# A change to a kernel

A Trainium2 kernel in Tile. Each change is traced through the code before it is run; then its result is given, and at the end why.

## The inputs

From the reference program:

~~~python
D_MODEL = 2048
BATCH = 1
SEQ = 512
DEPTH = 1
DEC_BATCH = 8
DEC_SEQ = 16
PAST_LEN = 256
CHUNK = 64
MIX_WIDTH = D_MODEL
CONV_WIDTH = MIX_WIDTH // 2
CONV_KERNEL = 31
CONV_STATE = CONV_KERNEL - 1
HG_WIDTH = MIX_WIDTH - CONV_WIDTH
HG_HEAD_DIM = 128
HG_HEADS = HG_WIDTH // HG_HEAD_DIM
HG_BLOCK = CHUNK // 4
D_FF = ((8 * D_MODEL + 767) // 768) * 256
IN_COLS = 2 * CONV_WIDTH + 4 * HG_WIDTH
SPLITS = [CONV_WIDTH, 2 * CONV_WIDTH, 2 * CONV_WIDTH + HG_WIDTH,
          2 * CONV_WIDTH + 2 * HG_WIDTH, 2 * CONV_WIDTH + 3 * HG_WIDTH]
ALPHA = (2.0 * DEPTH) ** 0.25
BETA = (8.0 * DEPTH) ** -0.25
LN_EPS = 1e-5
kernel_name = "hymba_conformer_hgrn2_stream_step"
_first_inputs = setup_inputs
_narrow_inputs = setup_inputs
~~~

The reference program's inputs, by name, type and shape:

~~~text
x_prompt: float32 [1, 512, 2048]
x_sample: float32 [8, 16, 2048]
cache_conv: float32 [1, 8, 30, 1024]
state_hgrn: float32 [1, 8, 8, 128, 128]
w_in: float32 [1, 2048, 6144]
b_in: float32 [1, 6144]
w_dw: float32 [1, 31, 1024]
b_dw: float32 [1, 1024]
conv_norm_g: float32 [1, 1024]
conv_norm_b: float32 [1, 1024]
hg_lower_bounds: float32 [2, 1024]
hg_norm_g: float32 [1, 128]
w_out: float32 [1, 2048, 2048]
ln1_g: float32 [1, 2048]
ln1_b: float32 [1, 2048]
w_gate: float32 [1, 2048, 5632]
w_up: float32 [1, 2048, 5632]
w_down: float32 [1, 5632, 2048]
ln2_g: float32 [1, 2048]
ln2_b: float32 [1, 2048]
~~~

## The kernel

This version passes the check below. Parts that the changes do not touch are left out, as marked.

~~~python
from collections import deque
from contextlib import ExitStack
import numpy as np
import concourse.bass as bass
import concourse.tile as tile
from concourse import mybir
from concourse._compat import with_exitstack
F32 = mybir.dt.float32
F32R = mybir.dt.float32r
U8 = mybir.dt.uint8
AF = mybir.ActivationFunctionType
ALU = mybir.AluOpType
AX = mybir.AxisListType
PSUM = bass.MemoryType.PSUM
P = 128
D = 2048
KD = D // P
NTOK = 640
TH = NTOK // 2
SEQ = 512
NB = 8
LB = 16
CW = 1024
CT = CW // P
TAPS = 31
HIST = TAPS - 1
# ... lines 27 to 36 stand in the diff
DEFER = 4
NORM_AT = 6
PRODUCTS = ((1, 2), (6, 7), (5, 3), (4,))
STORED = ((4,), (6, 7), (5, 3))
BUDGET = 2.5
SHARE = 0.8
SPARE = 1.8
MIXERS = "c0 c1 h0 c2 h1 c3 c4 h2 c5 h3 c6 c7 h4 h5 h6 h7".split()
LEVELS = (2, 4, 8, 16, 32, 64)
C_BIN = 0
C_WDW = C_BIN + 48
C_BDW = C_WDW + CT * TAPS
C_CNG = C_BDW + CT
# ... lines 50 to 58 left out
M_ONES = M_ID + P
# ... lines 60 to 63 left out
def kernel_body(ctx, tc, xT, cacheT, s_in, w_in, w_out, w_last, w_gate, w_up, w_down,
                               params, consts, masks, yT, conv_p, hg_p, conv_s, hg_s):
    nc = tc.nc
    vec, act, pool, pe = nc.vector, nc.scalar, nc.gpsimd, nc.tensor
    cp = ctx.enter_context(tc.tile_pool(name="cp", bufs=1))
    wp = ctx.enter_context(tc.tile_pool(name="wp", bufs=3))
    xp = ctx.enter_context(tc.tile_pool(name="xp", bufs=1))
    tp = ctx.enter_context(tc.tile_pool(name="tp", bufs=4))
    sp = ctx.enter_context(tc.tile_pool(name="sp", bufs=2))
    dp = ctx.enter_context(tc.tile_pool(name="dp", bufs=1, space=bass.MemoryType.DRAM))
    pg = ctx.enter_context(tc.tile_pool(name="pg", bufs=2, space=PSUM))
    ph = ctx.enter_context(tc.tile_pool(name="ph", bufs=2, space=PSUM))
    def psg():
        return pg.tile([P, 2, 512], F32, tag="g", name="psg")
    def psd():
        return ph.tile([P, 2, 512], F32, tag="h", name="psd")
    def psh():
        return ph.tile([P, 1024], F32, tag="h", name="psh")
    def tmp(shape=(P, NTOK)):
        return tp.tile(list(shape), F32, tag="tmp", name="tmp")
    ctx.enter_context(tc.manual_schedule(engines={mybir.EngineType.PE, mybir.EngineType.DVE, mybir.EngineType.Activation}))
    mixer = ExitStack()
    hp = mixer.enter_context(tc.tile_pool(name="hp", bufs=1))
# ... lines 87 to 92 left out
    ones = con[:, M_ONES:M_ONES + P]
    pairs = con[:, M_PAIRS:M_PAIRS + P]
    smask = con[:, M_STREAM:M_STREAM + NB]
    eps = cp.tile([P, 1], F32, name="eps")
    vec.memset(eps, EPS)
    warm = cp.tile([P, 1], F32, name="warm")
    def load_constants():
        nc.sync.dma_start(par, params)
        nc.sync.dma_start(con, consts)
        mraw = hp.tile([P, len(LEVELS), P // 2], F32, tag="s0", name="mraw")
        nc.sync.dma_start(mraw, masks)
        pool.tensor_copy(msk, mraw)
    lanes = []
    fillers = deque()
    credit = [0.0]
    def tick(budget=BUDGET):
        credit[0] = min(credit[0], 0.0) + budget
        for g in list(lanes):
            try:
                credit[0] -= next(g)
# ... lines 113 to 119 stand in the diff
        except StopIteration:
            fillers.popleft()
            return 0.0
    def finish(g):
        for _ in g:
            pass
    def part(src, hi, lo, lows=None):
        act.copy(hi, src)
        low = lambda: vec.tensor_tensor(lo, src, hi.bitcast(F32), op=ALU.subtract)
        lows.append(low) if lows is not None else low()
    def columns(w, n=4):
        hi, lo = w
        return [(hi[:, P * q:P * (q + 1)], lo[:, P * q:P * (q + 1)]) for q in range(n)]
    feed = deque()
    sources = deque()
    ready = deque()
    lows = deque()
    rings = deque([wp] * 3)
    def take(ahead=None):
        if ahead is None:
            ahead = len(rings) - 1
        while (feed or sources) and len(ready) <= ahead:
            if not sources:
                sources.append(feed.popleft()())
            src = sources.popleft()
            n = src.shape[-1]
            hi, lo = (rings[0].tile([P, 512], F32R, tag=tag, name=tag, bufs=3 if rings[0] is wp else 1)[:, :n]
                      for tag in ("hi", "lo"))
            rings.rotate(-1)
            part(src, hi, lo, lows)
            if feed:
                sources.append(feed.popleft()())
            ready.append(columns((hi, lo), n // P))
        while len(lows) > len(ready) - 1:
            lows.popleft()()
        return ready.popleft()
    def settle():
        while lows:
# ... lines 158 to 182 stand in the diff
            pe.matmul(ps, w[0], xl, start=False, stop=False)
        for ps, (xh, xl) in zip(out, x):
            pe.matmul(ps, w[1], xh, start=False, stop=stop)
    def gemm(xs, out, done, each=None):
        for u in range(4):
            ws = take()
            for q in range(4):
                kt = 4 * u + q
                mac(out, ws[q], xs[kt], kt == 0, kt == KD - 1)
            tick()
            settle()
            if u == 3:
                credit[0] -= done() or 0.0
            if each:
                each(u)
    xs = {}
    def load_x(kt):
        t = tmp()
        with tc.high_priority(offset=5000):
            nc.sync.dma_start(t, xT[:, kt])
        xs[kt] = [split(kt, h, t[:, TH * h:TH * (h + 1)]) for h in range(2)]
    def first_pair(outs):
        load_x(0)
        for u in range(4):
            ws = []
            for i, out in enumerate(outs):
                ws.append(take(0 if u == 0 else 1 if u < 3 else None))
                if u == 0 and i == 0:
                    continue
                for kt in range(4 * u, 4 * u + 4):
                    if kt + 1 < KD and kt + 1 not in xs:
                        load_x(kt + 1)
                    for j in range(2) if u == 0 else (i,):
                        mac(outs[j], ws[j][kt % 4], xs[kt], kt == 0, kt == KD - 1)
# ... lines 217 to 220 left out
        settle()
    lbt = cp.tile([P, 5 * HEADS], F32, name="lbt")
    lm, e0, e1, lb, oml = (lbt[:, HEADS * i:HEADS * (i + 1)] for i in range(5))
    def lower_bounds():
        l0, l1 = par[:, C_LB:C_LB + HEADS], par[:, C_LB + HEADS:C_LB + 2 * HEADS]
        vec.tensor_tensor(lm, l0, l1, op=ALU.max)
        vec.tensor_tensor(e0, l0, lm, op=ALU.subtract)
        vec.tensor_tensor(e1, l1, lm, op=ALU.subtract)
        act.activation(e0, e0, AF.Exp)
        act.activation(e1, e1, AF.Exp)
        vec.tensor_tensor(e1, e0, e1, op=ALU.add)
        vec.reciprocal(e1, e1)
        vec.tensor_tensor(lb, e0, e1, op=ALU.mult)
        vec.tensor_scalar(oml, lb, -1.0, 1.0, op0=ALU.mult, op1=ALU.add)
    def log_rsqrt(dst, v):
        act.activation(dst, v, AF.Ln)
        yield 0.0
        act.activation(dst, dst, AF.Exp, scale=-0.5)
    def newton(dst, v, scr):
        vec.tensor_tensor(scr, dst, dst, op=ALU.mult)
        vec.scalar_tensor_tensor(scr, scr, -0.5, v, op0=ALU.mult, op1=ALU.mult)
        vec.scalar_tensor_tensor(dst, scr, 1.5, dst, op0=ALU.add, op1=ALU.mult)
    def both(ps):
# ... lines 244 to 249 stand in the diff
            mixed[i // 2, "pair"] = xp.tile([P, 2, NTOK], F32, tag=f"mx{i // 2}", name="mx")
        mixed[i] = mixed[i // 2, "pair"][:, i % 2]
        return mixed[i]
    def conv_tile(c):
        pb = psg()
        pa = psh().rearrange("p (h n) -> p h n", h=2) if c == 0 else psg()
        cv = new_mixed(c)
        u = hp.tile([P, HIST + SEQ], F32, tag="u", name="u", bufs=2)
        us = hp.tile([P, NB, HIST + LB], F32, tag="us", name="us", bufs=2)
        pool.memset(u[:, :HIST], 0.0)
        hist = tmp((P, NB, HIST))
        pool.dma_start(hist, cacheT[c])
        pool.tensor_copy(us[:, :, :HIST], hist)
        def streams(ap):
            return ap.rearrange("p (b l) -> p b l", b=NB)
        def gate():
            act.activation(by_half(cv), both(pb), AF.Sigmoid, bias=col(C_BIN + CT + c))
        def glu():
            for out, a, g in ((u[:, HIST:HIST + TH], pa[:, 0, :TH], cv[:, :TH]),
                              (u[:, HIST + TH:], pa[:, 1, :SEQ - TH], cv[:, TH:SEQ]),
                              (us[:, :, HIST:], streams(pa[:, 1, SEQ - TH:TH]), streams(cv[:, SEQ:]))):
                vec.scalar_tensor_tensor(out, a, col(C_BIN + c), g, op0=ALU.add, op1=ALU.mult)
            st = tmp((P, HIST * (NB + 1)))
# ... lines 273 to 276 left out
            fillers.append(conv_taps(c, u, us))
# ... lines 278 to 287 left out
    def conv_taps(c, u, us):
# ... lines 289 to 291 left out
        for j in range(TAPS):
            for y, x in ((yp, u[:, j:j + SEQ]), (ys, us[:, :, j:j + LB])):
                if j == 0:
                    vec.tensor_scalar(y, x, col(w0), col(C_BDW + c), op0=ALU.mult, op1=ALU.add)
                else:
                    vec.scalar_tensor_tensor(y, x, col(w0 + j), y, op0=ALU.mult, op1=ALU.add)
            yield 0.93
        conv_sum(c)
        taps_done[0] += 1
        yield 0.7
    csum = sp.tile([P, NTOK], F32, tag="sums", name="csum")
    def conv_sum(c):
        if c == 1:
            vec.tensor_tensor(csum, mixed[0], mixed[1], op=ALU.add)
        elif c > 1:
            vec.tensor_tensor(csum, csum, mixed[c], op=ALU.add)
    def mean_of(t, out, n):
        for i in range(0, n, TH):
            j = i // TH
            pe.matmul(out[:, 512 * j:512 * j + TH], ones, t[:, i:i + TH], start=True, stop=True)
    def conv_norm():
        yield 0.0
        mean = psh()
        mean_of(csum, mean, NTOK)
        mv, *spare = [sp.tile([P, NTOK], F32, tag=tag, name="cn") for tag in ("xr", "xr", "sums")]
        act.activation(by_half(mv), by_half_ps(mean), AF.Copy, scale=float(D // CW))
        yield 0.0
# ... lines 319 to 328 left out
        var = psh()
        mean_of(csum, var, NTOK)
        rs, (v, sc) = csum, spare
        act.activation(by_half(v), by_half_ps(var), AF.Identity, bias=eps, scale=float(D // CW))
# ... lines 333 to 351 left out
        act.activation(by_half(sg), both(ps), AF.Sigmoid, bias=bias)
        vec.scalar_tensor_tensor(by_half(dst), both(ps), bias, by_half(sg), op0=ALU.add, op1=ALU.mult)
    def wide(tag):
        return sp.tile([P, NTOK], F32, tag=tag, name=tag, bufs=1)
# ... lines 356 to 359 left out
    def transposed(src, dst=None):
        ps = psh()
# ... lines 362 to 366 left out
    def head(h, each=None):
# ... lines 368 to 399 left out
    def recurrence(h, f, k, q, s0, late):
# ... lines 401 to 403 left out
        ps = psh()
# ... lines 405 to 414 left out
        for two in range(2):
# ... lines 416 to 425 left out
        vt, kt = wide("a6"), wide("a5")
        for i, m in enumerate(LEVELS):
# ... lines 428 to 445 left out
            t2 = tt[:, off:off + nb]
# ... lines 447 to 467 left out
        for c in range(1, 4):
            vec.scalar_tensor_tensor(st[:, c], st[:, c - 1], t128[:, c:c + 1], blk(pk, c),
                                     op0=ALU.mult, op1=ALU.add)
        pool.dma_start(hg_p[h], st[:, 3])
        for g in range(2):
            pe.matmul(pks[:, 512 * g:512 * (g + 1)], blk(kt, 4), vms[g], start=True, stop=True)
        yield -1.4
# ... lines 475 to 481 left out
        for b in range(NB):
            vec.scalar_tensor_tensor(s0[:, b], s0[:, b], t16[:, 32 + b:33 + b], blk(pks, b),
                                     op0=ALU.mult, op1=ALU.add)
        pool.dma_start(hg_s[:, h].rearrange("b k v -> k b v"), s0)
        sq = tmp()
        act.activation(sq, po[:, :NTOK], AF.Square)
        yield -1.5
        sm = hp.tile([P, 3, 5], F32, tag="sm", name="sm", bufs=2)
        ms, rs, sc = sm[:, 0], sm[:, 1], sm[:, 2]
        vec.tensor_reduce(ms, chunks(sq, 5), AX.X, ALU.add)
        vec.tensor_scalar(ms, ms, 1.0 / P, EPS, op0=ALU.mult, op1=ALU.add)
        act.activation(rs, ms, AF.Sqrt)
        yield 0.8
        vec.reciprocal(rs, rs)
        newton(rs, ms, sc)
        on = tmp()
        vec.tensor_tensor(chunks(on, 5), chunks(po, 5), rs.unsqueeze(2).to_broadcast([P, 5, P]), op=ALU.mult)
        yield 1.2
        pt = transposed(on)
        mx = new_mixed(CT + h)
        vec.scalar_tensor_tensor(mx, pt[:, :NTOK], col(C_NG), late["g"], op0=ALU.mult, op1=ALU.mult)
        yield 0.3
# ... lines 504 to 506 left out
    ms = {kt: [None, None] for kt in range(KD)}
    def split_mixed(kt, h):
        ms[kt][h] = split(kt, h, mixed[kt][:, TH * h:TH * (h + 1)])
    def split_early(u):
        for kt in range(4 * u, min(4 * u + 4, KD - 1)):
            split_mixed(kt, 0)
        if u == 0:
            raw = wp.tile([P, 1024], F32, tag="raw", name="raw")
            nc.sync.dma_start(raw[:, :DEFER * P], w_last)
            last_w.extend(hp.tile([P, HIST + SEQ], F32R, tag="u", name="wl", bufs=2) for _ in range(2))
            part(raw[:, :DEFER * P], *(t[:, :DEFER * P] for t in last_w))
    last_w = []
    def split_second():
        for kt in range(KD - 1):
            split_mixed(kt, 1)
            yield 0.8
    for u in range(4):
        feed_weights(*(w_in[n][:, u // 2, 512 * (u % 2):512 * (u % 2 + 1)] for n in (0, CT)), offset=5000)
    for job in MIXERS[1:]:
        i = int(job[1])
        tiles = (CT + i, i) if job[0] == "c" else [2 * CT + HEADS * g + i for g in (1, 0, 2, 3)]
        for n in tiles:
            for u in range(2):
                feed_weights(w_in[n][:, u])
    for h in range(2):
        for n in range(KD):
            for u in range(2):
                feed_weights(w_out[n][:, u, :1024 - P * (u == 1 and h == 0 and n < DEFER)])
    products = [((w_gate, w_up)[i % 2][i // 2], i < EARLY) for i in range(2 * QUADS)]
    for wq, _ in products[:EARLY]:
        for s in range(2):
            feed_weights(wq[s, 0, :, :512], wq[s, 1, :, :512])
    conv_tile(0)
    for job in MIXERS[1:]:
        i = int(job[1])
        if job[0] == "h":
            if i == NORM_AT:
                while fillers:
                    fill()
                lanes.append(conv_norm())
            head(i, split_early if i == HEADS - 1 else None)
            continue
        while taps_done[0] < i - 1:
            fill()
        conv_tile(i)
    fillers.append(split_second())
    res = {}
    hs = {kt: [None, None] for kt in range(KD)}
    def half(t, h):
        return t[:, TH * h:TH * (h + 1)]
    def res_pair(p, h):
        return res[p][:, :, TH * h:TH * (h + 1)]
    def pair_tmp():
        return tmp((P, 2, TH))
    def accumulate(sums, t, first):
        if first:
            vec.tensor_copy(sums, t)
        else:
            vec.tensor_tensor(sums, sums, t, op=ALU.add)
    def project(h, sums):
# ... lines 567 to 569 left out
        for p in range(KD // 2):
            ps = psg()
            xr = sp.tile([P, 2, TH], F32, tag="xr", name="xr")
            pool.dma_start(xr, xT[:, 2 * p:2 * p + 2, TH * h:TH * (h + 1)])
            wait = h == 0 and 2 * p < DEFER
            for j in range(2):
                kt = 0
                while kt < KD - wait:
                    for w in take():
                        mac([ps[:, j, :TH]], w, [ms[kt][h]], kt == 0, kt == KD - 1)
                        kt += 1
                    if kt in (8, KD - wait):
                        tick(SPARE)
                    settle()
            pend.append((p, ps, xr))
            if wait and 2 * p + 2 < DEFER:
                continue
            if wait:
                while lanes:
                    tick(SPARE)
                split_mixed(KD - 1, 0)
                split_mixed(KD - 1, 1)
                for p2, ps2, _ in pend:
                    for j in range(2):
                        mac([ps2[:, j, :TH]], wl[2 * p2 + j], [ms[KD - 1][h]], False, True)
                while fillers:
                    fill()
            for p2, ps2, xr2 in pend:
                if h == 0:
                    res[p2] = xp.tile([P, 2, NTOK], F32, tag=f"mx{p2}", name="res")
                r = res_pair(p2, h)
                vec.scalar_tensor_tensor(r, xr2, ALPHA, ps2[:, :, :TH], op0=ALU.mult, op1=ALU.add)
                accumulate(sums, r, p2 == 0)
            pend = []
    def mean_pair(sums, out):
        for j in range(2):
            pe.matmul(out, ones, sums[:, j], start=j == 0, stop=j == 1)
    def across(t):
        return t.unsqueeze(1).to_broadcast([P, 2, TH])
    h_d = [dp.tile([P, 2, NTOK], F32, name=f"h_d{p}") for p in range(KD // 2)]
    PAIRS = [0, 4, 1, 5, 2, 6, 3, 7]
    def norm1(h, sums):
        yield 0.0
        mean = psh()
        mean_pair(sums, mean[:, :TH])
        squares = deque()
        pairs = [res_pair(p, h) for p in PAIRS]
        step = 1 + h
# ... lines 618 to 628 left out
        var = psh()
        mean_pair(sums, var[:, :TH])
        t = pair_tmp()
        rs, (v, sc) = sums[:, 0], (t[:, 0], t[:, 1])
# ... lines 633 to 637 left out
        lows = deque()
# ... lines 639 to 652 left out
        if h == 0:
            for i, p in enumerate(PAIRS):
                r = res_pair(p, h)
                cost = 0.7 + run()
# ... lines 657 to 681 left out
    def pair_sums():
        return sp.tile([P, 2, TH], F32, tag="sums", name="sums")
    for h in range(2):
        sums = pair_sums()
# ... lines 686 to 688 left out
    gp = ctx.enter_context(tc.tile_pool(name="gp", bufs=5))
    rings.append(gp)
    KH = KD // 2
    b11, b21 = [hs[k][0] for k in range(KH)], [hs[KH + k][0] for k in range(KH)]
    t1, t2, t3, t4 = [], [], [], []
    def combine(k):
        lower, upper = res[k // 2][:, k % 2], res[k // 2 + KH // 2][:, k % 2]
# ... lines 696 to 711 left out
    later = deque()
    def follow(budget=SHARE):
        while later and budget > 0:
            cost, f = later.popleft()
            f()
            budget -= cost
# ... lines 718 to 723 left out
    def early(store):
        ps = psg()
        for s in range(2):
            product(ps[:, 0, :TH], b11, s)
            product(ps[:, 1, :TH], b21, s)
            if s == 0:
                tick()
        t = pair_sums()
        def first():
            act.copy(t[:, 0], ps[:, 0, :TH])
        def second():
            vec.tensor_tensor(t[:, 1], t[:, 0], ps[:, 1, :TH], op=ALU.add)
            pool.dma_start(store, t)
        later.extend([(SHARE, first), (0.4, second)])
        tick()
    def feed_quad(wq, stored):
        for s in range(2):
            a, mixes = {}, {}
            def mix(x, y, op):
                t = gp.tile([P, 512], F32, tag="S", name="S")
# ... lines 744 to 749 left out
                            t = wp.tile([P, 1024], F32, tag="raw", name="raw")
# ... lines 751 to 753 left out
            def s1(name, mixes=mixes, raw=raw):
                mixes[1] = mix(raw("21"), raw("22"), ALU.add)
                return raw(name)
            def s2(mixes=mixes, raw=raw):
                mixes[2] = mix(mixes[1], raw("11"), ALU.subtract)
                return mixes[2]
            forms = {
# ... lines 761 to 763 left out
                7: lambda raw=raw: mix(raw("11"), raw("21"), ALU.subtract),
                5: lambda mixes=mixes: mixes[1],
                3: lambda raw=raw, mixes=mixes: mix(raw("12"), mixes[2], ALU.subtract),
                4: (lambda s1=s1: s1("22")) if stored else lambda raw=raw: raw("22"),
            }
            for i in sum(STORED if stored else PRODUCTS, ()):
                feed.append(forms[i])
    banks = [psg, psd]
    def quad(stored, c11, c12, c21, c22, upper, lower):
        groups = PRODUCTS if stored is None else STORED
        bank = {}
        for group in groups:
            banks.reverse()
            ps = banks[0]()
            bank.update((i, ps[:, n, :TH]) for n, i in enumerate(group))
        operand = {1: b11, 2: b21, 3: b22, 4: t4, 5: t1, 6: t2, 7: t3}
        u, u2 = pair_sums(), pair_sums()
        p1 = u[:, 0]
        def add(out, x, i, op=ALU.add):
            return 0.4, lambda: vec.tensor_tensor(out, x, bank[i], op=op)
        sums = {
            2: [(0.0, lambda: act.copy(p1, bank[1])), add(c11, p1, 2)],
            7: [add(u[:, 1], p1, 6), add(u2[:, 0], u[:, 1], 7)],
            3: [add(c22, u2[:, 0], 5), add(u2[:, 1], u[:, 1], 5), add(c12, u2[:, 1], 3), (0.7, upper)],
        }
        sums.setdefault(4 if stored is None else 7, []).append(add(c21, u2[:, 0], 4, ALU.subtract))
        if stored is not None:
            pool.dma_start(p1, stored[:, 0])
            pool.dma_start(c11, stored[:, 1])
        for s in range(2):
            for i in sum(groups, ()):
# ... lines 795 to 813 stand in the diff
        def silu(e):
            sg = tmp()
            act.activation(sg, g[e], AF.Sigmoid)
            later.append((0.7, lambda: vec.tensor_tensor(g[e], g[e], sg, op=ALU.mult)))
        quad(stored[0], half(g[0], 0), half(g[0], 1), half(g[1], 0), half(g[1], 1),
             lambda: silu(0), lambda: silu(1))
# ... lines 820 to 839 stand in the diff
    while lanes:
        tick()
# ... lines 842 to 913 stand in the diff
        act.copy(m, stat[:, 0, :TH])
        vec.scalar_tensor_tensor(sc, m, -1.0, m, op0=ALU.mult, op1=ALU.mult)
        vec.tensor_tensor(v, sc, stat[:, 1, :TH], op=ALU.add)
        vec.tensor_scalar(v, v, 0.0, EPS, op0=ALU.max, op1=ALU.add)
        yield from log_rsqrt(rs, v)
        mine = (0, 2, 3, 5, 6, 7)
        if h == 0:
            yield 0.0
        else:
            for p in (1, 4):
                centred(p, h, pool, m)
            for p in mine[:3]:
                centred(p, h, vec, m)
        newton(rs, v, sc)
        if h == 0:
            for p in range(KD // 2 + 1):
                if p < KD // 2:
                    centred(p, h, vec, m)
                    normed(p, h, vec, rs)
                if p:
                    scaled(p - 1, h)
                yield 1.4
            return
        for p in (1, 4):
            normed(p, h, pool, rs)
        for i, p in enumerate(mine):
            if i + 3 < len(mine):
                centred(mine[i + 3], h, vec, m)
            normed(p, h, vec, rs)
            scaled(p, h, vec if p in (5, 7) else None)
            if p in (2, 5):
                scaled(p - 1, h)
    def centred(p, h, eng, m):
        r = res_pair(p, h)
        eng.tensor_tensor(r, r, across(m), op=ALU.subtract)
    def normed(p, h, eng, rs):
        r = res_pair(p, h)
        eng.tensor_tensor(r, r, across(rs), op=ALU.mult)
    def scaled(p, h, second=None):
        r = res_pair(p, h)
        for j in range(2):
            n = 2 * p + j
            g, b = col(C_L2G + n), col(C_L2B + n)
            if j and second is not None:
                second.tensor_scalar(r[:, j], r[:, j], g, b, op0=ALU.mult, op1=ALU.add)
# ... lines 959 to 999 stand in the diff
    f = lambda a: np.ascontiguousarray(a)
    x = np.concatenate([inp["x_prompt"].reshape(SEQ, D), inp["x_sample"].reshape(NB * LB, D)], axis=0)
    def tiles(w):
        n = w.shape[1] // P
        return f(w.reshape(2, 8, P, n, P).transpose(3, 2, 0, 1, 4).reshape(n, P, 2, 1024))
    def quads(w):
        return f(w.reshape(2, 2, 4, P, QUADS, 2, P).transpose(4, 1, 0, 3, 5, 2, 6).reshape(QUADS, 2, 2, P, 1024))
    def cols(v):
        return v.reshape(-1, P).T
    wd = inp["w_dw"][0].reshape(TAPS, CT, P).transpose(2, 1, 0).reshape(P, CT * TAPS)
    params = np.concatenate([
        cols(inp["b_in"][0]), wd, cols(inp["b_dw"][0]), cols(inp["conv_norm_g"][0]), cols(inp["conv_norm_b"][0]),
        cols(inp["hg_lower_bounds"]), cols(inp["hg_norm_g"][0]), cols(inp["ln1_g"][0]), cols(inp["ln1_b"][0]),
# ... lines 1013 to 1023 left out
    for j, m in enumerate(LEVELS):
        t = i.reshape(-1, 2, m)[:, 1].reshape(1, -1)
        msk[:, j] = (i[:, None] // (2 * m) == t // (2 * m)) & ((i[:, None] // m) % 2 == 0)
    return {
        "xT": f(x.reshape(NTOK, KD, P).transpose(2, 1, 0)),
# ... lines 1029 to 1035 left out
        "w_down": f(inp["w_down"][0].reshape(FT, P, KD, P).transpose(2, 1, 0, 3).reshape(KD, P, FT * P)),
# ... lines 1037 to 1040 left out
_OUTS = [("yT", (KD, P, NTOK)), ("conv_p", (CT, P, HIST)), ("hg_p", (HEADS, P, P)),
         ("conv_s", (CT, P, NB * HIST)), ("hg_s", (NB, HEADS, P, P))]
def kernel(**inputs):
    import concourse.bacc as bacc
    from concourse.bass_utils import run_bass_kernel_spmd
    arrays = _layout({k: np.asarray(v) for k, v in inputs.items()})
    nc = bacc.Bacc("TRN2", target_bir_lowering=False, num_devices=1)
    args = [nc.dram_tensor(n, a.shape, mybir.dt.from_np(a.dtype), kind="ExternalInput").ap()
            for n, a in arrays.items()]
    args += [nc.dram_tensor("o_" + n, s, F32, kind="ExternalOutput").ap() for n, s in _OUTS]
# ... lines 1051 to 1053 left out
    y, cvp, hgp, cvs, hgs = (np.asarray(r.results[0]["o_" + n]) for n, _ in _OUTS)
    y = y.reshape(D, NTOK).T
# ... lines 1056 to 1061 left out
~~~

## The check

Each version is built for the chip and then run in the instruction-level simulator with its race detector on. The run must end, and the outputs must be finite and agree with the reference within bounds. A version can fail by a data race, a semaphore race, a deadlock, NaN or inf, wrong values, a read of memory that it has not written, or a refusal by the build. The simulator fills memory that was never written with NaN and refuses most reads of bytes that still belong to an earlier tile. Tile gives a tile its slot at its first write; tiles of one tag take their slots in the order in which the code first writes them, while other ready work may be reordered; a deadlock over slots is found when the kernel is built.

## Change 1, to the kernel above

~~~diff
--- before.py
+++ after.py
@@ -27,10 +27,9 @@
 HEADS = 8
 DFF = 5632
 FT = DFF // P
-CHUNKS = [(0, 4), (4, 8), (12, 8), (20, 8), (28, 8), (36, 8)]
-NCHUNK = len(CHUNKS)
-LAST = (NCHUNK - 2, NCHUNK - 1)
 QUADS = FT // 2
+PAIRS_OUT = KD // 2
+DOWN = (1, 2, 6, 7, 4, 5, 3)
 EARLY = 20
 ALPHA = 2.0 ** 0.25
 EPS = 1e-5
@@ -113,7 +112,14 @@
             except StopIteration:
                 lanes.remove(g)
         while fillers and credit[0] > 0:
-            credit[0] -= fill()
+            cost = fill()
+            if cost is None:
+                break
+            credit[0] -= cost
+        ticks[0] += 1
+        if ticks[0] % 2:
+            next(summing, None)
+    ticks = [0]
     def fill():
         try:
             return next(fillers[0])
@@ -158,25 +164,29 @@
             lows.popleft()()
     def feed_weights(*srcs, offset=2500):
         raws = []
+        def width(src):
+            return src.shape[-1] * (src.shape[1] if len(src.shape) == 3 else 1)
         def raw():
             if not raws:
                 with tc.high_priority(offset=offset):
                     t = wp.tile([P, 1024], F32, tag="raw", name="raw")
                     j = 0
                     for src in srcs:
-                        nc.sync.dma_start(t[:, j:j + src.shape[-1]], src)
-                        j += src.shape[-1]
+                        out = t[:, j:j + width(src)]
+                        if len(src.shape) == 3:
+                            out = out.rearrange("p (j c) -> p j c", c=P)
+                        nc.sync.dma_start(out, src)
+                        j += width(src)
                 raws.append(t)
             return raws[0]
-        total = sum(src.shape[-1] for src in srcs)
+        total = sum(width(src) for src in srcs)
         for j in range(0, total, 512):
             w = min(512, total - j)
             feed.append(lambda j=j, w=w: raw()[:, j:j + w])
     def split(kt, half, src, lows=None):
-        hi = xp.tile([P, TH], F32R, tag=f"xh{kt}_{half}", name="xh")
-        lo = xp.tile([P, TH], F32R, tag=f"xl{kt}_{half}", name="xl")
-        part(src, hi, lo, lows)
-        return hi, lo
+        t = xp.tile([P, 2, TH], F32R, tag=f"x{kt}_{half}", name="x")
+        part(src, t[:, 0], t[:, 1], lows)
+        return t[:, 0], t[:, 1]
     def mac(out, w, x, start, stop):
         for ps, (xh, xl) in zip(out, x):
             pe.matmul(ps, w[0], xh, start=start, stop=False)
@@ -244,6 +254,26 @@
         return ps[:, :, :TH]
     def by_half(t):
         return t.rearrange("p (h n) -> p h n", h=2)
+    HALF = QUADS * P
+    s_d = {i: [dp.tile([P, HALF], F32, name=f"s{i}_{p}") for p in range(PAIRS_OUT)] for i in (5, 7, 6, 3)}
+    def quarter_of(p, r, c):
+        return w_down[2 * p + r, :, HALF * c:HALF * (c + 1)]
+    def sum_weights(out, src, accumulate):
+        if accumulate:
+            pool.dma_start(out, src, accum_op=ALU.add, max_dma_last_dim=2 * HALF)
+        else:
+            pool.dma_start(out, src)
+    def weight_sums():
+        for terms in (lambda p: [(5, quarter_of(p, 1, 0), quarter_of(p, 1, 1)),
+                                 (7, quarter_of(p, 0, 0), quarter_of(p, 1, 0))],
+                      lambda p: [(6, s_d[5][p], quarter_of(p, 0, 0))],
+                      lambda p: [(3, s_d[6][p], quarter_of(p, 0, 1))]):
+            for n in range(2):
+                for p in range(PAIRS_OUT):
+                    for i, *two in terms(p):
+                        sum_weights(s_d[i][p], two[n], n == 1)
+                        yield
+    summing = weight_sums()
     mixed = {}
     def new_mixed(i):
         if i % 2 == 0:
@@ -795,19 +825,11 @@
                 product(bank[i], operand[i], s)
                 if s == 1:
                     later.extend(sums.get(i, []))
+                    for f in after:
+                        f()
         later.append((0.7, lower))
-    act_d = [dp.tile([P, NTOK], F32, name=f"act_d{ft}") for ft in range(FT)]
-    def raw_act(c, i):
-        if c == 0 and i < 2:
-            t = gp.tile([P, NTOK], F32, tag="pre", name="pre", bufs=2)
-        else:
-            t = sp.tile([P, NTOK], F32, tag=f"a{i}", name="act", bufs=1)
-        pool.dma_start(t, act_d[CHUNKS[c][0] + i])
-        return t
-    def split_act(c, i, t):
-        return [split(2 * i + h, c % 2, half(t, h)) for h in range(2)]
-    def feed_down(c, n):
-        feed_weights(w_down[n, :, P * CHUNKS[c][0]:P * sum(CHUNKS[c])])
+    act_d = [dp.tile([P, 2, NTOK], F32, name=f"act_d{j}") for j in range(QUADS)]
+    t2_d = [dp.tile([P, 2, TH], F32, name=f"t2_d{jj}") for jj in range(QUADS // 2)]
     def swiglu(j):
         stored = early_d[2 * j:2 * j + 2] if 2 * j < EARLY else [None, None]
         g = [sp.tile([P, NTOK], F32, tag="xr", name="gu") for _ in range(2)]
@@ -820,20 +842,91 @@
         v = [tmp() for _ in range(2)]
         def store(e):
             vec.tensor_tensor(g[e], g[e], v[e], op=ALU.mult)
-            pool.dma_start(act_d[2 * j + e], g[e])
+            pool.dma_start(act_d[j][:, e], g[e])
+        if j == QUADS - 1:
+            after.append(begin)
         quad(stored[1], half(v[0], 0), half(v[0], 1), half(v[1], 0), half(v[1], 1),
              lambda: store(0), lambda: store(1))
+    spaces = deque([("x", k) for k in (*range(4), *range(8, 12))] + [("a", k) for k in range(4)] +
+                   [("y", k) for k in (*range(8, 12), *range(4))] + [("x", k) for k in (*range(4, 8), *range(12, 16))] +
+                   [("a", k) for k in range(4, 8)] + [("y", k) for k in (*range(12, 16), *range(4, 8))])
+    ops = {i: [] for i in DOWN}
+    progress = [-1, 0, 0]
+    def space():
+        kind, k = spaces[0]
+        spaces.rotate(-1)
+        if kind == "a":
+            return sp.tile([P, 2, TH], F32R, tag=f"a{k}", name="b", bufs=1)
+        return xp.tile([P, 2, TH], F32R, tag=f"x{k}_{int(kind == 'y')}", name="b")
+    def loads(i, jj):
+        parts = {1: ("11",), 2: ("21",), 6: ("22", "12", "11"), 7: ("22", "12"), 4: ("t2", "21"),
+                 5: ("12", "11"), 3: ("22",)}[i]
+        out = []
+        for n, name in enumerate(parts):
+            if n == 0:
+                t = gp.tile([P, 2, TH], F32, tag="pre", name="pre", bufs=2)
+            elif n == 1:
+                t = sp.tile([P, 2, TH], F32, tag="xr", name="pre2")
+            else:
+                t = pair_tmp()
+            if name == "t2":
+                pool.dma_start(t, t2_d[jj])
+            else:
+                pool.dma_start(t, half3(act_d[jj + QUADS // 2 * (int(name[0]) - 1)], int(name[1]) - 1))
+            out.append(t)
+        return out
+    def half3(t, h):
+        return t[:, :, TH * h:TH * (h + 1)]
+    def prepare(i):
+        nth = DOWN.index(i)
+        got = deque([loads(i, 0)])
+        yield None
+        for jj in range(QUADS // 2):
+            if jj + 1 < QUADS // 2:
+                got.append(loads(i, jj + 1))
+            t, *others = got.popleft()
+            if i == 6:
+                b12, b11_ = others
+                vec.tensor_tensor(b12, b12, b11_, op=ALU.subtract)
+                yield 0.85
+            for o in others[:1]:
+                vec.tensor_tensor(t, t, o, op=ALU.subtract)
+                yield 0.85
+            if i == 6:
+                pool.dma_start(t2_d[jj], t)
+            while nth and (progress[0] < nth - 1 or jj > 8 and progress[0] == nth - 1 and
+                           (progress[1] < PAIRS_OUT - 1 or progress[2] < 2)):
+                yield None
+            hi, lo = space(), space()
+            act.copy(hi, t)
+            yield None
+            vec.tensor_tensor(lo, t, hi.bitcast(F32), op=ALU.subtract)
+            ops[i].extend((hi[:, e], lo[:, e]) for e in range(2))
+            yield 0.85
+    def begin():
+        if not fillers:
+            fillers.append(prepare(DOWN[0]))
+        fill()
+    def down_weights(i, p, j, n):
+        w = {1: lambda: quarter_of(p, 0, 0), 2: lambda: quarter_of(p, 0, 1), 4: lambda: quarter_of(p, 1, 1)}
+        return (w[i]() if i in w else s_d[i][p])[:, P * j:P * (j + n)]
+    def runs(i):
+        if i == DOWN[0]:
+            return [(range(q, q + 4), [(j, min(4, QUADS - j)) for j in range(0, QUADS, 4)]) for q in (0, 4)]
+        return [((p,), [(j, min(8, QUADS - j)) for j in range(0, QUADS, 8)]) for p in range(PAIRS_OUT)]
+    def feed_down(i):
+        for group, turns in runs(i):
+            for j, n in turns:
+                step = 2 if n == 4 else 1
+                for p in group[::step]:
+                    feed_weights(*(down_weights(i, p + e, j, n) for e in range(step)))
     acts = []
     early_d = []
+    after = []
     for wq, stored in products:
         feed_quad(wq, stored)
-    for c in range(NCHUNK - 2):
-        for n in range(KD):
-            feed_down(c, n)
-    for h in range(2):
-        for c in LAST:
-            for n in range(KD):
-                feed_down(c, n)
+    for i in DOWN:
+        feed_down(i)
     for i in range(EARLY):
         early_d.append(dp.tile([P, 2, TH], F32, name=f"early{i}"))
         early(early_d[i])
@@ -842,72 +935,114 @@
     b22 = [hs[KH + k][1] for k in range(KH)]
     for j in range(QUADS):
         swiglu(j)
-    def down_macs(c, n, outs, halves, between=None):
-        i = 0
-        while i < CHUNKS[c][1]:
-            for w in take():
-                mac(outs, w, [acts[c][i][h] for h in halves], i == 0, i == CHUNKS[c][1] - 1)
-                i += 1
-            if len(halves) == 2 and i < CHUNKS[c][1]:
-                tick()
-            if between is not None:
-                between()
-                between = None
-            settle()
-    def down(c):
-        acts.append([])
-        fillers.append(stage(c + 1))
-        if c == NCHUNK - 3:
-            acts.append([])
-        for n in range(KD):
-            ps = psd() if n % 2 else psg()
-            down_macs(c, n, [ps[:, h, :TH] for h in range(2)], (0, 1))
-            if c == 0 and n % 2 == 0:
-                res[n // 2] = xp.tile([P, 2, NTOK], F32, tag=f"mx{n // 2}", name="res")
-                nc.sync.dma_start(res[n // 2], h_d[n // 2])
-            r = by_half(res[n // 2][:, n % 2])
-            if c == 0:
-                vec.scalar_tensor_tensor(r, r, ALPHA, ps[:, :, :TH], op0=ALU.mult, op1=ALU.add)
-            else:
-                vec.tensor_tensor(r, r, ps[:, :, :TH], op=ALU.add)
-            tick()
-        while fillers:
-            fill()
-    def stage(c):
-        for i in range(CHUNKS[c][1]):
-            t = raw_act(c, i)
-            yield 1.0
-            acts[c].append(split_act(c, i, t))
-            yield 1.5
-    def down_half(c, h, each, each_last=None):
-        for p in range(KD // 2):
-            if each_last is not None and p == KD // 2 - 1:
-                break
-            ps = psd() if p % 2 else psg()
-            for j in range(2):
-                down_macs(c, 2 * p + j, [ps[:, j, :TH]], (h,))
-                if j == 0:
-                    tick()
-            r = res_pair(p, h)
-            vec.tensor_tensor(r, r, ps[:, :, :TH], op=ALU.add)
-            each(p, r)
-            tick()
-        if each_last is None:
-            return
-        between = None
-        for n, ps in ((KD - 2, psd()), (KD - 1, psg())):
-            down_macs(c, n, [ps[:, 0, :TH]], (h,), between)
-            r = half(res[n // 2][:, n % 2], h)
-            vec.tensor_tensor(r, r, ps[:, 0, :TH], op=ALU.add)
-            between = each_last(n, r)
-        between()
-    def pivot(h, sums):
+    after.clear()
+    def quarter(p, r, h):
+        return res[p][:, r, TH * h:TH * (h + 1)]
+    def down(i, done, between=None):
+        nth = DOWN.index(i)
+        progress[:] = [nth, 0, 0]
+        if i != DOWN[-1]:
+            fillers.append(prepare(DOWN[nth + 1]))
+        bank = {}
+        for group, turns in runs(i):
+            for p in group:
+                if p % 2 == 0:
+                    banks.reverse()
+                    ps = banks[0]()
+                bank[p] = ps[:, p % 2, :TH]
+                if i == DOWN[0]:
+                    res[p] = xp.tile([P, 2, NTOK], F32, tag=f"mx{p}", name="res")
+                    nc.sync.dma_start(res[p], h_d[p])
+            for j0, n in turns:
+                for p in group:
+                    progress[1] = p
+                    j = j0
+                    while j < j0 + n:
+                        while len(ops[i]) < min(j + 4, QUADS):
+                            fill()
+                        for w in take():
+                            mac([bank[p]], w, [ops[i][j]], j == 0, j == QUADS - 1)
+                            j += 1
+                        progress[2] = j // 2
+                        tick(1.0)
+                        settle()
+                        follow()
+                        if between is not None and p == PAIRS_OUT - 1:
+                            between.popleft()() if between else None
+                    if j == QUADS:
+                        later.extend(done(p, bank[p]))
+    def add(out, x, i=ALU.add, cost=0.5):
+        return cost, lambda: vec.tensor_tensor(out, out, x, op=i)
+    def twice(x):
+        return x.unsqueeze(1).to_broadcast([P, 2, TH])
+    def lower(p):
+        return res[p][:, 1].rearrange("p (h t) -> p h t", h=2)
+    def done1(p, x):
+        two = res[p].rearrange("p r (h t) -> p r h t", h=2)
+        return [(0.85, lambda r=r, op=op: vec.scalar_tensor_tensor(two[:, r], two[:, r], ALPHA, twice(x),
+                                                                   op0=ALU.mult, op1=op))
+                for r, op in ((0, ALU.add), (1, ALU.subtract))]
+    def done2(p, x):
+        return [add(quarter(p, 0, 0), x)]
+    def done6(p, x):
+        return [add(lower(p), twice(x), cost=0.85), add(quarter(p, 0, 1), x, ALU.subtract)]
+    def done7(p, x):
+        return [add(lower(p), twice(x), ALU.subtract, cost=0.85)]
+    sums0 = []
+    def done4(p, x):
+        if p == 0:
+            sums0.append(pair_sums())
+        return [add(quarter(p, 1, 0), x, ALU.subtract),
+                (0.85, lambda: accumulate(sums0[0], res_pair(p, 0), p == 0))]
+    first = []
+    def done5(p, x):
+        if p == 0:
+            first.append(sp.tile([P, 2, TH], F32, tag="xr", name="first"))
+        return [add(quarter(p, 1, 1), x), add(quarter(p, 0, 1), x, ALU.subtract),
+                (0.5, lambda: accumulate(first[0][:, 0], quarter(p, 1, 1), p == 0))]
+    def pivot():
+        mean = psg()
+        pe.matmul(mean[:, 0, :TH], ones, first[0][:, 0], start=True, stop=True)
+        m = first[0][:, 1]
+        act.activation(m, mean[:, 0, :TH], AF.Copy, scale=2.0)
+        yield 0.0
+        for p in range(PAIRS_OUT):
+            r = res_pair(p, 1)
+            vec.tensor_tensor(r, r, across(m), op=ALU.subtract)
+            yield 0.85
+    def norm2_first(sums):
+        yield 0.0
         mean = psg()
         mean_pair(sums, mean[:, 0, :TH])
-        for p in range(KD // 2):
-            r = res_pair(p, h)
-            vec.tensor_tensor(r, r, across(mean[:, 0, :TH]), op=ALU.subtract)
-            yield 0.8
+        squares = deque()
+        for p in range(PAIRS_OUT + 2):
+            if p < PAIRS_OUT:
+                r = res_pair(p, 0)
+                vec.tensor_tensor(r, r, across(mean[:, 0, :TH]), op=ALU.subtract)
+            yield 0.85
+            if p > 1:
+                accumulate(sums, squares.popleft(), p == 2)
+            if 0 < p <= PAIRS_OUT:
+                squares.append(pair_tmp())
+                act.activation(squares[-1], res_pair(p - 1, 0), AF.Square)
+            yield 0.85
+        var = psg()
+        mean_pair(sums, var[:, 0, :TH])
+        t = pair_tmp()
+        rs, (v, sc) = sums[:, 0], (t[:, 0], t[:, 1])
+        act.activation(v, var[:, 0, :TH], AF.Identity, bias=eps)
+        yield from log_rsqrt(rs, v)
+        yield 0.0
+        newton(rs, v, sc)
+        yield 1.2
+        for p in range(PAIRS_OUT + 1):
+            if p < PAIRS_OUT:
+                normed(p, 0, vec, rs)
+            if p:
+                scaled(p - 1, 0)
+            yield 0.85
+    def flush():
+        follow(1e9)
     def norm2(h, stat, sums, squares):
         m, v, sc = sums[:, 0], sums[:, 1], squares[:, 0]
         rs = squares[:, 1]
@@ -959,41 +1094,48 @@
             else:
                 act.activation(r[:, j], r[:, j], AF.Identity, bias=b, scale=g)
         nc.sync.dma_start(yT[2 * p:2 * p + 2, :, TH * h:TH * (h + 1)].rearrange("n p t -> p n t"), r)
-    acts.append([split_act(0, i, raw_act(0, i)) for i in range(CHUNKS[0][1])])
     follow(1e9)
-    for c in range(NCHUNK - 2):
-        down(c)
-    fillers.append(stage(NCHUNK - 1))
-    for h in range(2):
-        first = by_half(gp.tile([P, NTOK], F32, tag="pre", name="first", bufs=2))
-        down_half(LAST[0], h, lambda p, r: accumulate(first, r, p == 0))
-        while fillers:
-            fill()
-        lanes.append(pivot(h, first))
-        sums, squares = pair_sums(), pair_sums()
-        stat = []
-        def each(p, r):
-            sq = pair_tmp()
-            act.activation(sq, r, AF.Square)
-            accumulate(sums, r, p == 0)
-            accumulate(squares, sq, p == 0)
-        def total(j, terms, start, stop):
-            for i, t in enumerate(terms):
-                pe.matmul(stat[0][:, j, :TH], ones, t, start=start and i == 0, stop=stop and i == len(terms) - 1)
-        def each_last(n, r):
-            sq = tmp((P, TH))
-            if n == KD - 1:
-                act.activation(warm, eps, AF.Ln)
-            act.activation(sq, r, AF.Square)
-            def sum_up():
-                if n == KD - 2:
-                    stat.append(psd())
-                for j, t, partial in ((0, r, sums), (1, sq, squares)):
-                    before = [partial[:, 0], partial[:, 1]] if n == KD - 2 else []
-                    total(j, before + [t], n == KD - 2, n == KD - 1)
-            return sum_up
-        down_half(LAST[1], h, each, each_last)
-        lanes.append(norm2(h, stat[0], sums, squares))
+    for i, done in zip(DOWN, (done1, done2, done6, done7, done4, done5)):
+        down(i, done)
+        if i == 4:
+            follow(1e9)
+            lanes.append(norm2_first(sums0[0]))
+    follow(1e9)
+    lanes.append(pivot())
+    sums, squares = pair_sums(), pair_sums()
+    stat = []
+    def total(j, terms, start, stop):
+        for i, t in enumerate(terms):
+            pe.matmul(stat[0][:, j, :TH], ones, t, start=start and i == 0, stop=stop and i == len(terms) - 1)
+    def square(out, x):
+        return 0.0, lambda: act.activation(out, x, AF.Square)
+    def done3(p, x):
+        r = quarter(p, 0, 1)
+        if p == PAIRS_OUT - 1:
+            last.append((r, x))
+            return []
+        pair, sq = res_pair(p, 1), pair_tmp()
+        return [add(r, x), square(sq, pair), (0.85, lambda: accumulate(sums, pair, p == 0)),
+                (0.85, lambda: accumulate(squares, sq, p == 0))]
+    last = []
+    def most():
+        r, sq = quarter(PAIRS_OUT - 1, 1, 1), tmp((P, TH))
+        act.activation(warm, eps, AF.Ln)
+        act.activation(sq, r, AF.Square)
+        def sum_up():
+            stat.append(psd())
+            for j, t, partial in ((0, r, sums), (1, sq, squares)):
+                total(j, [partial[:, 0], partial[:, 1], t], True, False)
+        return sum_up
+    rest = []
+    down(DOWN[-1], done3, deque([lambda: None, lambda: None, lambda: rest.append(most()),
+                                 lambda: None, lambda: rest.pop()()]))
+    (r, x), sq = last[0], tmp((P, TH))
+    vec.tensor_tensor(r, r, x, op=ALU.add)
+    act.activation(sq, r, AF.Square)
+    total(0, [r], False, True)
+    total(1, [sq], False, True)
+    lanes.append(norm2(1, stat[0], sums, squares))
     while lanes:
         tick()
 def _layout(inp):
~~~

### Trace

1. The diff, hunk by hunk.
- Constants: `CHUNKS` goes; `PAIRS_OUT = 8`, `DOWN = (1, 2, 6, 7, 4, 5, 3)` arrive.
- `tick`: a filler yielding `None` ends the round; every second tick advances `summing`.
- `feed_weights`: widths of 3-D sources. `split`: one `[P, 2, TH]` tile, tag `x{kt}_{half}`, replaces tags `xh`, `xl`.
- `weight_sums`: DRAM tiles `s_d[5,7,6,3][p]`, accumulating Pool DMAs.
- `quad`: runs `after`. `act_d` becomes 22 tiles `[P, 2, NTOK]`; `t2_d` is new.
- `prepare`, `space`, `loads`: down-projection operands over tags `x`, `a`, `pre`, `xr`, `tmp`.
- `down`, `done1` to `done5`, `pivot`, `norm2_first`, `done3`, `most`: seven products replace the chunk loops.

2. Algebra. `s_d[5] = A21+A22`, `s_d[7] = A11+A21`, `s_d[6] = s5+A11`, `s_d[3] = s6+A12`; every sign is plus. Does a seven-product form exist with these? In the Winograd form, negate A21 and A22: S1 = -s5, S2 = -s6, S3 = s7, S4 = s3, and the lower output row is negated. Then C11 = P1+P2; C12 = P1-P6-P5+P3; C21 = -P1+P6-P7-P4; C22 = -P1+P6-P7+P5.
`done1` adds P1 to row 0 and subtracts it from row 1. `done6` adds to `lower(p)` and subtracts from `quarter(p, 0, 1)`. `done7` subtracts from the lower row, `done4` from C21, `done5` adds to C22 and subtracts from C12, `done3` adds to C12. All seven agree.

3. Operands. For 6, `b12 - b11_` is T1, then `t - b12` is B22-T1 = T2, stored in `t2_d[jj]`. For 7, B22-B12; for 4, T2-B21; for 5, B12-B11; for 3, B22. `act_d[jj + 11*c]` holds ft 22c+2jj and the next, while `quarter_of(p, r, c)` starts at column 2816c and `P * j` selects ft 22c+j. `ops[i]` reaches 11*2 = 22 entries. The indices match.

4. Weight stream. Product 1: turn (0,4) feeds p and p+1 as 512+512, and `down` takes four columns for p and then four for p+1. Turn (20,2) feeds 256 columns per p, two per take. Other products: 8, 8, 6 columns, as 512+512 twice, then 512+256. Feeding and taking stay in step, last trip included.

5. Are all `s_d` tiles written before a feed reads them? The generator has 32+16+16 = 64 steps, one per two ticks, so about 128 ticks. `MIXERS[1:]` holds seven conv and eight head jobs, hence 7*2+8*4 = 46 weight tiles. At four ticks per `gemm` that is some 184, before `project` adds more. Sources are pulled lazily in feed order, after the 20 early products and 22 swiglus. Each accumulate `n == 1` follows the plain write to the same DRAM tile, and the Trainium skill's DMA page says a DMA that accumulates must wait for the earlier DMA's semaphore. Tile derives that wait from the shared tile. Accumulation is issued from `pool`, the engine that page requires. How the builder treats `max_dma_last_dim=2 * HALF` is not printed and remains a risk.

6. Space. Each `x` tile is 2*320*4 = 2560 bytes, against two of 1280 before. `a{k}`, `xr`, `sums`, `tmp` and `pre` also hold 2560-byte tiles as before. SBUF does not visibly grow.

7. Slot reuse in `space()`. The ring has 8+4+8+8+4+8 = 40 entries, and a product takes 22. Product n+1 reaches n's first slot at entry 40-22 = 18, which is jj = 9. The guard `jj > 8 ... progress[1] < PAIRS_OUT - 1 or progress[2] < 2` holds jj 9 and 10 until the last p has emitted j = 4, so matmuls for operand pairs 0 and 1 are issued. For jj 0 to 8 the slots belong to product n-1's jj 2 to 10, finished when `progress[0]` equals n. No new tile is written before its predecessor's readers are emitted, which closes the slot cycle.

8. Can the fill loop spin? `while len(ops[i]) < min(j + 4, QUADS): fill()` needs `prepare(i)` at the head of `fillers`. On entering `down(i)`, `progress[0] = nth`, so both guard terms are false for `prepare(i)` and it proceeds. The next generator sits behind it. The loop ends at 22 entries.

9. The early start. `begin` runs after each `s == 1` product of the last quad: seven calls. The first loads, then two calls per jj, so jj reaches 2, using `x0_0` to `x3_0`, `x8_0`, `x9_0`. Those held `b11[0..3]` and `b21[0..1]`, consumed at `s == 0`. Even with a tick per product, about 19 fills stay below the 24 that would exhaust `prepare(1)` and let `begin` append a second copy. Its sources `act_d[0..10]` come from quads well before j = 21; `follow(1e9)` precedes `down`, so `act_d[21]` is stored before `prepare(2)` reads it. The body of `product` and the layout of t1..t4 are left out.

10. Short-lived pools. `pre` and `xr` hold jj and jj+1: two slots each. Product 6 adds two `tmp` of four. `first` is created at the end of p = 0 of product 5 and takes an `xr` slot at its first write, early in p = 1; by then all 22 operands of 5 exist, and `prepare(3)` loads only `pre`.

11. `sums` has two slots. `sums0` lives through `norm2_first`, whose yields number 1+20+1+1+1+9 = 33, one per tick. Product 5 makes 8*6 = 48 ticks, so the lane ends before the two `pair_sums()` of the last product.

12. PSUM. Each `ps` is two banks, one per p, so a `start=True` in one bank does not clear another group's bits. Product 1 interleaves four p over four banks. During product 5, `mean` occupies one `g` slot for about 16 ticks, while a product tile changes every 12 takes and alternates `g` and `h`. At most two `g` tiles are live. `stat` uses an `h` slot whose older tile, two pairs back, has been drained. Every vector instruction has a single PSUM input.

13. Is product 3's statistic complete? `pivot` subtracts from pair p at its tick p+2; `done3(p)` is queued at tick 6(p+1), so the shift precedes each sum. `done3(6)` costs 0.5+0+0.85+0.85: the first follow of p = 7 issues three entries, the second the last. `sum_up` is the fifth take, after all of them. The last quarter is added after the loop with `start=False, stop=True`. `most` covers `quarter(7, 1, 1)`, already final after product 5.

14. Is half 0 final when `norm2_first` starts? C11 needs 1 and 2, C21 needs 1, 6, 7 and 4. All precede it, and `follow(1e9)` drains them. Products 5 and 3 write half 1 only. The squares deque pushes pair p-1 and pops at p = 2 to 9, eight each.

15. Weighing. No traced place fails. The riskiest new access is `act.copy(hi, t)` into a recycled operand slot, closed by the `jj > 8` guard. What remains is the builder's acceptance of the accumulating DMA and the unseen placement of t1..t4. The forecast is a pass.

Verdict before the run: it passes the check (chance of passing: 77 in 100).

### Result

The version passed the check. It also gave the right result on a Trainium2 chip.

## Why change 1 passed

A near version deadlocked:

~~~text
DeadlockException: Deadlock detected!
Tile raw_28726 (needed by I-28727, InstDMACopy from kernel.py::183) is waiting for a slot of tag 'raw' (without tag= or offset=, a tile's tag is its name) of pool 'wp' (bufs=3); all of that tag's slots are held by raw_28621, raw_28661, raw_28696.
Tile sums_28511 (needed by I-28657, InstTensorCopy from kernel.py::618) is waiting for a slot of tag 'sums' (without tag= or offset=, a tile's tag is its name) of pool 'sp' (bufs=2); all of that tag's slots are held by sums_27691, sums_28510.
[cut]
~~~

From that version to this one (the hunks that bear on the fault; 9 others are left out):

~~~diff
--- before.py
+++ after.py
@@ -1024,6 +998,6 @@
     def done5(p, x):
         if p == 0:
-            first.append(pair_sums())
-        return [add(res_pair(p, 1), twice(x), cost=0.85),
+            first.append(sp.tile([P, 2, TH], F32, tag="xr", name="first"))
+        return [add(quarter(p, 1, 1), x), add(quarter(p, 0, 1), x, ALU.subtract),
                 (0.5, lambda: accumulate(first[0][:, 0], quarter(p, 1, 1), p == 0))]
     def pivot():
~~~

The tightest place is the tag of `first`. Its half `m = first[0][:,1]` is read by every subtraction of `pivot`, one per tick in product 3. The last, p = 7, comes at tick 9.

`done3(0)` is queued after tick 6. The follow after tick 7 issues its first three entries, and the follow after tick 8 issues `accumulate(squares, sq, p == 0)`, the first write of `squares`. That write precedes the last read of `m` in code order, on a vector engine under `manual_schedule`.

The passing line `first.append(sp.tile([P, 2, TH], F32, tag="xr", name="first"))` leaves both `sums` slots to `sums` and `squares`.

The near version has `first.append(pair_sums())`: three tiles for `bufs=2`. In the message `sums_28511`, wanted by an InstTensorCopy, is likely `squares`. The holders `sums_28510` and `sums_27691` are likely `sums` and `first`. The copy waits for a slot that only a later subtraction frees; the `raw` wait is likely a consequence.

The rule is from the code and message: a tile's first write may not wait on a reader placed behind it in the same ordered stream.

The trace in hindsight. The forecast was right. Steps 10 and 11 came nearest: `first` in `xr`, and `sums` with two slots. Neither compared the first write of `squares` with the last subtraction of `pivot`.

Step 13 is false at "already final after product 5": `pivot` subtracts `m` from `res_pair(7, 1)`, which contains `quarter(7, 1, 1)`, at tick 9 of product 3. Its use still holds, since `most` runs at the third take of p = 7, tick 45.

Step 9 rested on left-out lines for `product` and the operand tags, and on a guess for "about 19 fills". The result settles the accumulating DMA with `max_dma_last_dim` and the placement of t1 to t4.

To carry over. When a working tile is added to a tag with few slots in an ordered schedule, list the tiles live together and check, tick by tick, that the oldest tile's last reader is issued before the first write of the tile that needs its slot.
